# A change to a kernel

A Trainium2 kernel in raw Bass. Each change is traced through the code before it is run; then its result is given, and at the end why.

## The inputs

From the reference program:

~~~python
D_MODEL = 1024
BATCH = 1
SEQ = 256
DEPTH = 2
HEAD_DIM = 64
ROPE_DIM = HEAD_DIM // 4
ROPE_THETA = 500000.0
NORM_EPS = 1e-6
Q_BLOCK = 128
SCALE = HEAD_DIM ** -0.5
NEG = -1e30
FORCE = 1e9
NSA_HEADS = 5
CMP_BLOCK = 32
CMP_STRIDE = 16
CMP_HIDDEN = 128
SLC_BLOCK = 64
SLC_TOPN = 16
WIN = 512
DSA_HEADS = 5
IDX_HEADS = 8
IDX_DIM = 32
IDX_ROPE_DIM = IDX_DIM // 4
DSA_TOPK_MAX = 256
DIL_PAIRS = ((128, 1), (512, 4), (2048, 16))
DIL_HEADS_PER_GROUP = 2
DIL_HEADS = len(DIL_PAIRS) * DIL_HEADS_PER_GROUP
DIL_KEYS = DIL_PAIRS[0][0] // DIL_PAIRS[0][1] + 1
D_MIX = (NSA_HEADS + DSA_HEADS + DIL_HEADS) * HEAD_DIM
D_FF = 2816
CONV_WIDTH = 3
IN_SPLITS = (
    NSA_HEADS * HEAD_DIM,
    HEAD_DIM, HEAD_DIM,
    HEAD_DIM, HEAD_DIM,
    HEAD_DIM, HEAD_DIM,
    3 * NSA_HEADS,
    DSA_HEADS * HEAD_DIM, HEAD_DIM, HEAD_DIM,
    IDX_HEADS * IDX_DIM, IDX_DIM, IDX_HEADS,
    DIL_HEADS * HEAD_DIM, DIL_HEADS * HEAD_DIM, DIL_HEADS * HEAD_DIM,
)
DEPTH_2 = 1
def setup_inputs(seed=0):
    out = dict(first_inputs(seed))
    for name, value in second_inputs(seed + 1).items():
        if name != "x":
            out[name + "_2"] = value
    return out
def setup_inputs(seed=0):
    import zlib
    import numpy as np
    out = dict(_drawn_inputs(seed))
    spreads = {}
    factors = {'cmp_pos': 4.847,
     'conv_b': 3.905,
     'lru_b_a_2': 64.0,
     'lru_b_x_2': 52.181,
     'hgrn_norm_2': 3.982,
     'lru_conv_b_2': 4.097}
    for name, (base, spread) in spreads.items():
        noise = np.random.default_rng([zlib.crc32(name.encode()), seed]).standard_normal(out[name].shape)
        drawn = base * np.exp(spread * noise) if base else spread * noise
        out[name] = jnp.asarray(drawn.astype(out[name].dtype))
    for name, factor in factors.items():
        out[name] = (out[name] * factor).astype(out[name].dtype)
    return out
~~~

## The kernel

This version passes the check below. Parts that the changes do not touch are left out, as marked.

~~~python
from contextlib import ExitStack
from itertools import zip_longest
import numpy as np
import concourse.bass as bass
from concourse import mybir
F32 = mybir.dt.float32
F32R = mybir.dt.float32r
BF16 = mybir.dt.bfloat16
ALU = mybir.AluOpType
ACT = mybir.ActivationFunctionType
AX = mybir.AxisListType
D = 1024
# ... lines 13 to 105 left out
    def wait_ge(self, sem, value):
        if self.seen.get(sem.name, 0) < value:
            self.e.wait_ge(sem, value)
            self.seen[sem.name] = value
# ... lines 110 to 114 left out
def program(nc, wst, prm, msk, prm2, gains, lvl, xt, x, out):
    ctx = ExitStack()
    with ctx:
# ... lines 118 to 273 left out
        (hi, squares, diag, hh_done, proj0, qk_a, gate_exp, relu, tanh_h, exped, pt_a, last_v, ce_turned, mix_hh, act,
         ff_low, ff_cc, ff_tanh, gh_done, gated, normed_a, sums_hi, tokens_hi, squared_u) = act_all = signals(
            SQ, "hi squares diag hh_done proj0 qk_a gate_exp relu tanh_h exped pt_a last_v ce_turned mix_hh act "
                "ff_low ff_cc ff_tanh gh_done gated normed_a sums_hi tokens_hi squared_u")
# ... lines 278 to 323 left out
        downs = [tile_at[2, "down", j, 0] for j in range(16)]
        last_out = tile_at[2, "out", 1, 1]
        ODD_SLOT = 3
        def split_slot(m):
            if m in ups:
                return nth[ups[ups.index(m) % 2]] % SPL
            if m == downs[15]:
                return split_slot(ups[14])
            if m in downs:
                return ODD_SLOT if downs.index(m) % 2 else nth[last_out] % SPL
            return nth[m] % SPL
        def slot_before(m):
            if m in ups[2:]:
                return ups[ups.index(m) - 2]
            if m == downs[15]:
                return ups[14]
            if m in downs:
                return downs[downs.index(m) - 2] if downs.index(m) > 1 else last_out
# ... lines 342 to 455 left out
        def tensor_program(e):
# ... lines 457 to 461 left out
            def weights_ready(m):
                q.wait_ge(*hi[m])
# ... lines 464 to 513 left out
            def very_first(m, banks, ready):
                wh, wl = (w.rearrange("p (k c) -> p k c", k=4) for w in parts(m))
                for pair in range(2):
                    for t in range(2):
                        s, o = slice(128 * t, 128 * t + 128), PB[banks[t]][:, :]
                        bank_free(banks[t])
                        for k in (2 * pair, 2 * pair + 1):
                            q.wait_ge(*(hi[m] if k == 3 else hi["quarter", k]))
# ... lines 522 to 613 left out
            def wide(m, banks, ready):
                wh, wl = (w.rearrange("p (k c) -> p k c", k=8) for w in parts(m))
                blocks = [(slice(j * 128, j * 128 + 128), PB[banks[j]]) for j in range(2)]
                q.wait_ge(*hi[m])
# ... lines 618 to 630 left out
            def narrow_block(j, i):
# ... lines 632 to 634 left out
                q.wait_ge(*hi[m])
# ... lines 636 to 643 left out
            def quarter_products(j, *names):
                m = downs[j]
# ... lines 646 to 719 left out
            def layer(l):
# ... lines 721 to 773 left out
                else:
                    very_first(first, (0, 1), n1)
                    second = tile_at[l, "in", 0, 1]
                    weights_high_first(second, (0, 1), 4, (hi["half", second], hi[second]), n1)
# ... lines 778 to 1223 left out
        def scalar_program(e):
            q = SQ
            def split(m):
# ... lines 1227 to 1232 left out
                if is_last(m):
                    e.activation(stacked(m)[:, :, 0, :], raw[:, m % RAW, 0:w].rearrange("p (k c) -> p k c", k=8),
                                 ACT.Copy).then_inc(*hi(m))
                elif in_halves(m):
                    for c, done in ((0, hi("half", m)), (CH // 2, hi(m))):
                        s = slice(c, c + CH // 2)
                        e.activation(whi[:, split_slot(m), s], raw[:, m % RAW, s], ACT.Copy).then_inc(*done)
                else:
                    e.activation(parts(m)[0][:, 0:w], raw[:, m % RAW, 0:w], ACT.Copy).then_inc(*hi(m))
# ... lines 1242 to 1268 left out
            def layer(l):
# ... lines 1270 to 1299 left out
                def split_quarter(k):
                    s = slice(512 * k, 512 * k + 512)
                    q.wait_ge(*(landed(0) if k >= 2 else (s_half[0], 16)))
                    e.activation(whi[:, 0, s], raw[:, 0, s], ACT.Copy).then_inc(*(hi(0) if k == 3 else hi("quarter", k)))
                def split_halves(m):
                    for c in range(0, CH, 1024):
                        q.wait_ge(*(landed(m) if c or m > 1 else (s_half[m], 16)))
                        e.activation(whi[:, m, c:c + 1024], raw[:, m, c:c + 1024],
                                     ACT.Copy).then_inc(*(hi(m) if c else hi("half", m)))
# ... lines 1309 to 1505 left out
            def second_block():
# ... lines 1507 to 1700 left out
                def square_up(j):
                    both = E[:, 2 * (j % 2):2 * (j % 2) + 2, 0:L]
                    q.wait_ge(*ff_low[2, j, 1])
                    if j > 1:
                        q.wait_ge(*gl_done[downs[j - 2]])
                        q.wait_ge(*tokens_sum[j - 2])
                    e.activation((cc, th)[j % 2][:, :, :], both, ACT.Square).then_inc(*squared_u(j))
                def quarters_high(j):
                    q.wait_ge(*landed(downs[j]))
                    q.wait_ge(*landing(s_t1, j))
                    q.wait_ge(*used[slot_before(downs[j])])
                    e.activation(parts(downs[j])[0], raw[:, downs[j] % RAW, :], ACT.Copy).then_inc(*hi(downs[j]))
                def sums_high(j):
                    q.wait_ge(*summed_w[j])
                    q.wait_ge(*landing(s_q3, j))
                    q.wait_ge(*(used[downs[13]] if j == 15 else sums_used[j - 1] if j else used[last_out]))
                    e.activation(sums_parts(j)[0], sums_at[j % 2], ACT.Copy).then_inc(*sums_hi(j))
                def features_high(j):
# ... lines 1719 to 1721 left out
                    e.activation(gh[:, j % 2, :, :], (cc, th)[j % 2][:, :, :], ACT.Copy).then_inc(*gh_done(downs[j]))
# ... lines 1723 to 1756 left out
        def vector_program(e):
            q = VQ
            def split(m):
# ... lines 1760 to 1762 left out
                q.wait_ge(*hi[m])
# ... lines 1764 to 1834 left out
            def layer(l):
# ... lines 1836 to 1892 left out
                def split_quarter(k):
                    s = slice(512 * k, 512 * k + 512)
                    q.wait_ge(*(hi[0] if k == 3 else hi["quarter", k]))
                    e.tensor_tensor(wlo[:, 0, s], raw[:, 0, s], whi[:, 0, s].bitcast(F32),
                                    ALU.subtract).then_inc(*(lo_v(0) if k == 3 else lo_v("quarter", k)))
                def split_halves(m):
                    for c in range(0, CH, 1024):
                        s = slice(c, c + 1024)
                        q.wait_ge(*(hi[m] if c else hi["half", m]))
# ... lines 1902 to 2224 left out
            def second_block():
# ... lines 2226 to 2499 left out
                            q.wait_ge(*signal[key])
                            q.wait_ge(*gated[n, half, t])
                            gt, ms = GT[:, n % 2, t, c], MT[:, t, c]
                            e.scalar_tensor_tensor(gt if n else ms, gt, 1.0, PB[branch_bank(n, half, t)][:, :], ALU.add,
                                                   ALU.mult).then_inc(*b_used(n, half, t))
                            if not (n or half or t):
                                next(deep)
                            if n:
                                q.wait_ge(*q.prev)
                                e.tensor_tensor(ms, ms, gt, ALU.add).then_inc(*b_used(n, half, t, "sum"))
                ahead(2, "branch", BRANCHES[3], 1)
                ahead(2, "out", 0, 0)
                merged_low(1)
                ahead(2, "out", 1, 0)
                ahead(2, "out", 0, 1)
                q.wait_ge(*dve["final"])
                post_gain("post1", 0, 0, 32)
                post_gain("post1", 1, 0, 32)
                for t in range(2):
                    q.wait_ge(*squares["post1", t, 1])
                    mean("post1", t)
                    post_gain("post1", t, 1, 32)
                    post_add("post1", t)
                n = ("lp", 2)
                low_half(n, 0, par2("lp"))
                low_half(n, 1, par2("lp"))
                ahead(2, "out", 1, 1)
                zl = norm_of[n]
                def input_scale():
                    means(n)
                    for t in range(2):
                        q.wait_ge(*mean_sq[n, t])
                        v = e.scalar_tensor_tensor(zl[:, 6 + t:7 + t], zl[:, 4 + t:5 + t], 1e-6, zl[:, 4 + t:5 + t],
                                                   ALU.mult, ALU.mult)
                    v.then_inc(*dve("lp"))
                def weight_sums(j):
                    r, o = raw[:, downs[j] % RAW, :], sums_at[j % 2]
                    q.wait_ge(*landed(downs[j]))
                    q.wait_ge(*landing(s_t1, j))
                    if j > 1:
                        q.wait_ge(*sums_lo[j - 2])
                    e.tensor_tensor(o[:, 512:1024], r[:, 1536:2048], r[:, 1024:1536], ALU.add).then_inc(*dve())
                    q.wait_ge(*q.prev)
                    e.tensor_tensor(o[:, 0:512], o[:, 512:1024], r[:, 512:1024], ALU.add).then_inc(*summed_w(j))
                def sums_low(j):
                    q.wait_ge(*sums_hi[j])
                    high, low = sums_parts(j)
                    e.tensor_tensor(low, sums_at[j % 2], high.bitcast(F32), ALU.subtract).then_inc(*sums_lo(j))
                def token_blocks(j):
                    z = (cc, th)[j % 2][:, :, :]
                    if j:
                        q.wait_ge(*squared_u[j])
                        q.wait_ge(*tokens_lo[j - 1])
                    else:
                        for i in range(2):
                            q.wait_ge(*ff_low[2, j, i])
                        both = E[:, 0:2, :].rearrange("p f (h q) -> p f h q", h=2)
                        e.tensor_tensor(z, both[:, :, 0, :], both[:, :, 1, :], ALU.add).then_inc(*ff_sum(2, j))
                        q.wait_ge(*ff_sum[2, j])
                        e.scalar_tensor_tensor(z, z, 0.0, z, ALU.max, ALU.mult).then_inc(*ff_glu(2, j))
                        q.wait_ge(*ff_glu[2, j])
                    g = z.rearrange("p f (t q) -> p (f t) q", t=2)
                    ts = token_sums.rearrange("p (i q) -> p i q", i=4)
                    e.tensor_tensor(ts[:, 0:2, :], g[:, 0:2, :], g[:, 1:4:2, :], ALU.subtract).then_inc(*dve())
                    q.wait_ge(*q.prev)
                    e.tensor_tensor(ts[:, 2, :], ts[:, 0, :], g[:, 3, :], ALU.add).then_inc(*dve())
                    q.wait_ge(*q.prev)
                    e.tensor_tensor(ts[:, 3, :], ts[:, 2, :], g[:, 2, :], ALU.subtract).then_inc(*tokens_sum(j))
                def features_low(j):
                    m = downs[j]
                    q.wait_ge(*gh_done[m])
                    e.tensor_tensor(gl[:, j % 2, :, :], (cc, th)[j % 2][:, :, :], gh[:, j % 2, :, :].bitcast(F32),
                                    ALU.subtract).then_inc(*gl_done(m))
                    q.wait_ge(*tokens_hi[j])
                    e.tensor_tensor(tokens_low[j % 2], token_sums, tokens_high[j % 2].bitcast(F32),
                                    ALU.subtract).then_inc(*tokens_lo(j))
                weight_sums(0)
                split(downs[0])
                for j in range(16):
                    if j == 1:
# ... lines 2580 to 2596 stand in the diff
                def bank(i):
                    q.wait_ge(*product[i])
                    return PB[PRODUCTB[i]][:, :]
                q.wait_ge(*act["first product"])
                e.tensor_tensor(total_at[0, 0], one, bank(2), ALU.add).then_inc(*total(0, 0))
                e.tensor_tensor(up, bank(6), one, ALU.subtract).then_inc(*dve())
                q.wait_ge(*q.prev)
                e.tensor_tensor(side, up, bank(3), ALU.subtract).then_inc(*dve("side"))
                e.tensor_tensor(upper, up, bank(7), ALU.subtract).then_inc(*dve())
                q.wait_ge(*q.prev)
                e.tensor_tensor(total_at[1, 0], bank(4), upper, ALU.subtract).then_inc(*total(1, 0))
                e.tensor_tensor(total_at[1, 1], upper, bank(5), ALU.add).then_inc(*total(1, 1))
                q.wait_ge(*dve["side"])
                e.tensor_tensor(total_at[0, 1], side, bank(5), ALU.add).then_inc(*total(0, 1))
                zz = norm_of["post2"]
                q.wait_ge(s_gb, 48)
                for t in (1, 0):
                    q.wait_ge(*total[t, 1])
                    e.tensor_tensor(XN[:, t, 512:1024], total_at[t, 1], gb[:, 512:1024], ALU.mult).then_inc(*b_used("post2", t, 1))
                    for c in range(2):
                        q.wait_ge(*squares["post2", t, c])
                    q.wait_ge(*dve["lp"])
                    e.scalar_tensor_tensor(zz[:, 4 + t:5 + t], zz[:, 2 * t:2 * t + 1], zl[:, 6 + t:7 + t],
                                           zz[:, 2 * t + 1:2 * t + 2], ALU.add, ALU.add).then_inc(*mean_sq("post2", t))
                for t in (1, 0):
                    q.wait_ge(*powed["post2", t])
                    q.wait_ge(*gain_g[t])
                    q.wait_ge(*b_used["post2", t, 1])
                    for c in range(2):
                        cs = slice(512 * c, 512 * c + 512)
                        e.scalar_tensor_tensor(X[:, t, cs], XN[:, t, cs], zz[:, 6 + t:7 + t], X[:, t, cs], ALU.mult,
                                               ALU.add).then_inc(*x_new("post2", t, c))
            e.memset(PT[:, 0, 256:272], 0.0).then_inc(*zeroed("PT"))
            e.memset(PT[:, 1, :], 0.0).then_inc(*dve("warm"))
            e.memset(half, -0.5).then_inc(*dve("half"))
            e.memset(kcm, 0.0).then_inc(*dve("kcm"))
            layer(0)
            layer(1)
            second_block()
        def pool_program(e):
            q = GQ
            def split(m):
                if not on_pool(m) and not low_shared(m):
                    return
                w = CH // 2 if low_shared(m) else plan[m][5]
                q.wait_ge(*(hi["half", m] if in_halves(m) else hi[m]))
                if slot_before(m) is not None:
                    q.wait_ge(*used[slot_before(m)])
                for c in range(0, w, PIECE):
                    s = slice(c, c + PIECE)
                    if c == CH // 2 and in_halves(m):
                        q.wait_ge(*hi[m])
                    if is_last(m):
                        k = slice(c // 64, (c + PIECE) // 64)
                        g = e.tensor_tensor(stacked(m)[:, k, 1, :], raw[:, m % RAW, s].rearrange("p (k c) -> p k c", c=64),
                                            stacked(m)[:, k, 0, :].bitcast(F32), ALU.subtract)
                        continue
                    g = e.tensor_tensor(wlo[:, split_slot(m), s], raw[:, m % RAW, s], whi[:, split_slot(m), s].bitcast(F32),
                                        ALU.subtract)
                g.then_inc(*lo_g(m))
# ... lines 2657 to 2662 stand in the diff
                            accum_op=ALU.add).then_inc(landing(s_q3, j)[0], 16)
            def post_gain(t):
                q.wait_ge(s_gb, 48)
                q.wait_ge(*total[t, 0])
                for c in range(0, 512, PIECE):
                    s = slice(c, c + PIECE)
                    g = e.tensor_tensor(XN[:, t, s], total_at[t, 0][:, s], gb[:, s], ALU.mult)
                g.then_inc(*gain_g(t))
            def root(n, tokens=(0, 1)):
                z = norm_of[n]
                q.wait_ge(*dve["half"])
                for t in tokens:
                    q.wait_ge(*mean_sq[n, t])
                    e.tensor_tensor(z[:, 6 + t:7 + t], z[:, 4 + t:5 + t], half[:, 0:1], ALU.pow).then_inc(*powed(n, t))
            def ahead_to(n0, *tile):
                n1 = min(nth[tile_at[tile]] + AHEAD, len(order) - 1)
                for n in range(n0, n1 + 1):
                    split(order[n])
                return n1 + 1
            m = 0
            for l in range(2):
                root(("n1", l))
                m = ahead_to(m, l, "in", 2, 1)
                for t in range(2):
                    q.wait_ge(*proj(l, 2, t))
                q.wait_ge(s_prm, 16)
                rope(e, q, rt_g, pool, roped_g(l, "qb"), C_QB + 64, 8, 64, 8, "cosh", "sinh")
                m = ahead_to(m, l, "in", 3, 0)
                for t in range(2):
                    q.wait_ge(*proj(l, 3, t))
                rope(e, q, rt_g, pool, roped_g(l, "qc"), C_QC + 256, 8, 64, 8, "cosh", "sinh")
                m = ahead_to(m, l, "out", 1, 1)
                q.wait_ge(*mm_val[l, LAST])
                e.memset(ones, 1.0).then_inc(*ones_set(l))
                root(("n2", l))
                m = ahead_to(m, l, "down", 10, 0)
            q.wait_ge(*ff_glu[1, 6])
            for zz in (Z[0], rl[:, 0, :]):
                g = e.memset(zz, 0.0)
            g.then_inc(*zero_g("scan"))
            z, zf = norm_of["mp", 2], norm_of["final"]
            for t in range(2):
                q.wait_ge(*mean_sq["both", t])
                e.tensor_tensor(z[:, 6 + t:7 + t], zf[:, 4 + t:5 + t], half[:, 0:1], ALU.pow).then_inc(*powed(("mp", 2), t))
            m = ahead_to(m, 2, "tok", 0, 0)
            for t in range(2):
                q.wait_ge(*mean_sq[("mp", 2), t])
                e.tensor_tensor(zf[:, 6 + t:7 + t], z[:, 4 + t:5 + t], half[:, 0:1], ALU.pow).then_inc(*powed("final", t))
            m = ahead_to(m, 2, "tok", 0, 1)
            m = ahead_to(m, 2, "gate", BRANCHES[2], 1)
            q.wait_ge(*mean_sq["scan"])
            e.tensor_tensor(r8, ss8, half, ALU.pow).then_inc(*powed("scan"))
            m = ahead_to(m, 2, "out", 1, 1)
            q.wait_ge(*mm_small["scan", 1])
            e.memset(PT[:, 1, :], 0.0).then_inc(*zero_g("sums"))
            root("post1")
            for j in range(16):
                weight_blocks(j)
            for t in range(2):
                post_gain(t)
            root("post2", (1, 0))
        def sync_program(e):
            q = DQ
            def load_xt(h):
                e.dma_start(XN[:, h, :].rearrange("p (i c) -> p i c", i=2),
                            xt[2 * h:2 * h + 2].rearrange("i p c -> p i c")).then_inc(s_xt[h], 16)
            def load_halves(m):
                quarters = wst[m].rearrange("(i a) (b c) -> i (a b) c", i=4, b=4)
                for h, landing in enumerate((s_half[m], s_raw[m])):
                    e.dma_start(raw[:, m, 1024 * h:1024 * h + 1024].rearrange("p (i c) -> p i c", i=2),
                                quarters[2 * h:2 * h + 2].rearrange("i p c -> p i c")).then_inc(landing, 16)
            def load(m):
                w = plan[m][5]
                if m >= RAW:
                    if is_raw(m - RAW):
                        q.wait_ge(*mm_cmp[m - RAW])
                    else:
                        q.wait_ge(*hi[m - RAW])
                        for low in lows(m - RAW):
                            q.wait_ge(*low)
# ... lines 2743 to 2756 left out
            for m in range(RAW, NT):
# ... lines 2758 to 2772 left out
                if m in downs:
                    j = downs.index(m)
# ... lines 2775 to 2942 left out
~~~

## The check

Each version is built for the chip and then run in the instruction-level simulator with its race detector on. The run must end, and the outputs must be finite and agree with the reference within bounds. A version can fail by a data race, a semaphore race, a deadlock, NaN or inf, wrong values, a read of memory that it has not written, or a refusal by the build. The simulator fills memory that was never written with NaN and refuses most reads of bytes that still belong to an earlier tile.

## Change 1, to the kernel above

~~~diff
--- before.py
+++ after.py
@@ -2580,17 +2580,18 @@
                         input_scale()
                     if 0 < j < 15:
                         split(ups[j + 1])
-                    if j:
-                        weight_sums(j)
                     if j > 1:
                         split(downs[j - 1])
                     if j:
                         features_low(j - 1)
                     if j == 15:
+                        weight_sums(15)
                         split(downs[15])
                     if j:
                         sums_low(j - 1)
                     token_blocks(j)
+                    if 0 < j < 15:
+                        weight_sums(j)
                 features_low(15)
                 sums_low(15)
                 one, up, upper, side = E[:, 0, :], sums_at[0][:, 512:1024], sums_at[0][:, 1024:1536], E[:, 1, :]
@@ -2657,6 +2658,9 @@
             def weight_blocks(j):
                 m = downs[j]
                 q.wait_ge(*landed(m))
+                if j > 1:
+                    q.wait_ge(*hi[downs[j - 2]])
+                    q.wait_ge(*sums_hi[j - 2])
                 e.dma_start(raw[:, m % RAW, 1024:1536], wst[m, :, 0:512], accum_op=ALU.add).then_inc(landing(s_t1, j)[0], 16)
                 q.wait_ge(*landing(s_b22, j))
                 e.dma_start(sums_at[j % 2][:, 1024:1536], wst[m, :, 1024:1536],
~~~

### Trace

1. The diff, in order.
 - Vector loop: `weight_sums(j)` leaves the place before `split(downs[j - 1])`. For j = 1..14 it now follows `token_blocks(j)`. For j = 15 it stands after `features_low(14)` and before `split(downs[15])`. It touches `raw`, `sums_at[j % 2]`, `s_t1`, `summed_w`.
 - Pool `weight_blocks`: for j > 1, two new waits, on `hi[downs[j - 2]]` and `sums_hi[j - 2]`, before the first accumulating DMA.

2. Is each j emitted once? `weight_sums(0)` stays before the loop, 1..14 come at the iteration end, 15 in its own branch. That is sixteen calls and sixteen `summed_w(j)`, so `sums_high(j)` always has a producer.

3. Vector order by hand.
 - j = 1: `features_low(0)`, `sums_low(0)`, `token_blocks(1)`, `weight_sums(1)`.
 - j = 7: `split(ups[8])`, `split(downs[6])`, `features_low(6)`, `sums_low(6)`, `token_blocks(7)`, `weight_sums(7)`.
 - j = 15: `split(downs[14])`, `features_low(14)`, `weight_sums(15)`, `split(downs[15])`, `sums_low(14)`, `token_blocks(15)`.

4. Can a new load overwrite `raw` before the later `weight_sums(j)` has read it? The reload of a slot waits `hi[m - RAW]` and every `low in lows(m - RAW)`. `split(downs[j])` runs in iteration j + 1, after `weight_sums(j)` at the end of j; for 15 it is the next call. The Trainium skill gives VectorE a strict FIFO queue, and the second add of `weight_sums` follows a wait on the first. The relative order with the low split is the same as before, so the reuse chain through the low part still covers the reads.

5. Can the two adds collide in `sums_at`? `weight_sums(7)` writes columns 0:1024 of `sums_at[1]` and waits `sums_lo[5]`, produced in iteration 6 on the same queue. `sums_low(6)` reads `sums_at[0]`. The Pool DMA writes columns 1024:1536, which are disjoint. For j = 15, `sums_lo[13]` comes from iteration 14. No overlap.

6. Does `q.prev` still name the right add? In `weight_sums` the first add increments `dve()` and the next line waits `q.prev`; nothing stands between them after the move. The second add reads columns 512:1024 after that wait.

7. Can a wait on `s_t1` be met by a later increment? `landing(s_t1, j)` takes j, and if it alternates with j % 2, DMA j must follow every wait for j - 2, or the increments which that wait counted. Those waits are in `quarters_high(j - 2)` and `weight_sums(j - 2)`. The second is now later on Vector. The new Pool waits cover both: `hi[downs[j - 2]]` follows the Scalar wait, and `sums_hi[j - 2]` follows `summed_w[j - 2]`, which follows the Vector wait. It also follows the `s_q3` wait of j - 2. For j = 2 this means j = 0; for j = 15, j = 13. Closed by the added lines for a semaphore alternating with j, and for one semaphore per j there is nothing to close.

8. Do the Pool waits close a cycle? `weight_blocks(15)` needs `sums_hi[13]`, which needs `weight_sums(13)`, `landing(s_q3, 13)` and `sums_used[12]`. Pool issued the j = 13 DMAs two trips earlier. A cycle closes if Scalar places `quarters_high(j)` before `sums_high(j - 2)`. The Scalar loop order is left out. `quarters_high(j)` waits `used[slot_before(downs[j])]`, for middle j the use of `downs[j - 2]`, so it is already two tiles behind.

9. Does the later `weight_sums(j)` close a cycle with Scalar? `sums_high(j)` now needs `token_blocks(j)`, hence `squared_u[j]`, `gh_done[downs[j - 1]]` and `tokens_hi[j - 1]`. For 1 ≤ j ≤ 14 `sums_high(j)` already waits `sums_used[j - 1]`. If that product uses the token sums of j - 1, `features_high(j - 1)` must already precede it. `square_up(j)` waits `tokens_sum[j - 2]` and `gl_done[downs[j - 2]]`, which Vector reaches early. Whether Scalar puts it before `sums_high(j)` is not printed; nothing printed makes it later.

10. The last trip: `sums_high(15)` waits `used[downs[13]]` in place of `sums_used[j - 1]`, so it might stand earlier on Scalar. `weight_sums(15)` now needs `gh_done[downs[14]]` and `tokens_hi[14]` first. It is kept ahead of `split(downs[15])` and `sums_low(14)`, so Vector does not wait for `hi[downs[15]]` or `sums_hi[14]` before providing `summed_w[15]`. A cycle appears only if Scalar issues `sums_high(15)` before `features_high(14)`; those lines are left out.

11. Weighing: arithmetic and operands are unchanged, no bytes are added, and memory reuse stays ordered. The riskiest access is the Pool DMA increment on `s_t1`, closed by `q.wait_ge(*sums_hi[j - 2])`. The remaining exposure is a deadlock through the unprinted Scalar order. The forecast is a pass.

Verdict before the run: it passes the check (chance of passing: 69 in 100).

### Result

The version passed the check. It also gave the right result on a Trainium2 chip.

## Why change 1 passed

A near version failed with a semaphore race:

~~~text
SemaphoreRace: Pool (I-11119) increments semaphore 195:s_t11 from 112 to 128 and is not ordered after Activation (I-8040)'s wait for it >= 112, which can be met by Pool (I-11111) (incremented it to 112) and also by this update: on hardware the wait may pass after either.
~~~

From that version to this one:

~~~diff
--- before.py
+++ after.py
@@ -2659,4 +2659,7 @@
                 m = downs[j]
                 q.wait_ge(*landed(m))
+                if j > 1:
+                    q.wait_ge(*hi[downs[j - 2]])
+                    q.wait_ge(*sums_hi[j - 2])
                 e.dma_start(raw[:, m % RAW, 1024:1536], wst[m, :, 0:512], accum_op=ALU.add).then_inc(landing(s_t1, j)[0], 16)
                 q.wait_ge(*landing(s_b22, j))
~~~

The risk is reuse of the semaphore behind `landing(s_t1, j)`. The near version has the same moved `weight_sums` calls and lacks only the two Pool waits. Its message names `s_t11` going from 112 to 128. At 16 per odd j, 112 is the seventh increment, j = 13, and 128 is j = 15. The Activation wait for 112 is therefore likely the `landing(s_t1, j)` wait in `quarters_high(13)`.

The rule behind the message: an increment that an earlier wait did not count must be ordered after that wait, or after the increments that the wait counted. `q.wait_ge(*hi[downs[j - 2]])` supplies the order after the wait. Scalar increments `hi(downs[13])` on the activation behind its `s_t1` wait, so Pool issues DMA 15 only afterwards. `sums_hi[13]` covers Vector's wait: the activation that increments it waits on `summed_w[13]`, which `weight_sums(13)` increments after its own `s_t1` wait, and on `s_q3`.

The Trainium skill's DMA page gives the hardware reason for caution: two DMAs in flight on one semaphore can fill the count early. The kernel before the change had no such Pool waits. What ordered it lies in left-out lines, likely the loads behind `landed(m)` or `s_b22` depending on the earlier Vector work.

The trace in hindsight. The forecast was right. Step 7 decided it: it asked whether `s_t1` alternates with j % 2 and closed that with the two added waits. The message fits the alternation: the name `s_t11` ends in an index, and counted over the odd j the seventh and eighth increments of 16 are j = 13 and j = 15. Step 10's "only if" is too narrow: `weight_sums(15)` now also follows `split(downs[14])`, whose printed wait on `hi[m]`, unless a left-out line skips it, makes `quarters_high(14)` another call that Scalar must issue before `sums_high(15)`. Step 3's list for j = 1 leaves out `input_scale()` and `split(ups[2])`, without effect on its finding. Steps 8, 9 and 10 left the deadlock doubt open on the unprinted Scalar order; the pass settles it for this schedule. Step 4 leaned on the left-out bodies of `split` and `lows`. Step 11 singled out `sums_hi[j - 2]` as the closing line, whereas the wait the message names is closed directly by `hi[downs[j - 2]]`.

To carry over. When a consumer is moved later and its DMA semaphore is shared by trips j and j - 2, check that, before it issues trip j, the issuing queue waits on something that follows every engine's wait for trip j - 2, or the increments which that wait counted.
